# A change to a kernel

A Trainium2 kernel in raw Bass. Each change is traced through the code before it is run; then its result is given, and at the end why.

## The inputs

From the reference program:

~~~python
D_MODEL = 1024
BATCH = 1
SEQ = 512
DEPTH = 1
CTX_LEN = 256
GRID_W = 64
NORM_EPS = 1e-6
RW_HEAD = 64
RW_HEADS = D_MODEL // RW_HEAD
RW_DIM = RW_HEADS * RW_HEAD
RW_DECAY_LORA = 64
RW_AAA_LORA = 64
RW_GATE_LORA = 128
RW_GN_EPS = 64e-5
RW_COLS = 3 * RW_DIM + 2 * RW_DECAY_LORA + 2 * RW_AAA_LORA + RW_GATE_LORA
RW_SPLITS = (RW_DIM, 2 * RW_DIM, 3 * RW_DIM, 3 * RW_DIM + 2 * RW_DECAY_LORA, 3 * RW_DIM + 2 * RW_DECAY_LORA + 2 * RW_AAA_LORA)
SSM_DIM = 2 * D_MODEL
SSM_HEAD = 64
SSM_HEADS = SSM_DIM // SSM_HEAD
SSM_GROUPS = 4
SSM_HPG = SSM_HEADS // SSM_GROUPS
SSM_STATE = 128
SSM_CONV = 5
SSM_CHUNK = 128
SSM_BC = SSM_GROUPS * SSM_STATE
SSM_CONV_DIM = SSM_DIM + 2 * SSM_BC
SSM_COLS = SSM_DIM + SSM_CONV_DIM + 2 * SSM_HEADS
GATE_COLS = 2 * D_MODEL
N_IN = RW_COLS + SSM_COLS + GATE_COLS
IN_SPLITS = (RW_COLS, RW_COLS + SSM_COLS)
N_EXPERTS = 16
EXPERT_FF = 1024
EC_CAPACITY = 2
F32 = jnp.float32
DEPTH_2 = 2
N_MIXERS = 2
N_HGRN_LAYERS = DEPTH_2 // 2
def setup_inputs(seed=0):
    out = dict(first_inputs(seed))
    for name, value in second_inputs(seed + 1).items():
        if name != "x":
            out[name + "_2"] = value
    return out
def setup_inputs(seed=0):
    import zlib
    import numpy as np
    out = dict(_drawn_inputs(seed))
    spreads = {}
    factors = {'norm2_post': 8.0,
     'rw_w2': 3.039,
     'rw_a0': 3.124,
     'rw_ln_w': 6.165,
     'rw_ln_b': 5.531,
     'ssm_conv_b': 2.825,
     'ssm_d': 4.442,
     'ssm_norm': 4.393,
     'ctx_2': 3.279,
     'norm1_g_2': 4.995,
     'norm2_g_2': 2.816,
     'attn_q_gain_2': 8.0,
     'attn_k_gain_2': 8.0,
     'attn_sink_2': 8.0,
     'hgrn_o_gain_2': 8.0,
     'hgrn_lb_logits_2': 6.599,
     'ffn_conv_b_2': 8.0}
    for name, (base, spread) in spreads.items():
        noise = np.random.default_rng([zlib.crc32(name.encode()), seed]).standard_normal(out[name].shape)
        drawn = base * np.exp(spread * noise) if base else spread * noise
        out[name] = jnp.asarray(drawn.astype(out[name].dtype))
    for name, factor in factors.items():
        out[name] = (out[name] * factor).astype(out[name].dtype)
    return out
~~~

## The kernel

This version passes the check below. Parts that the changes do not touch are left out, as marked.

~~~python
from contextlib import ExitStack
import numpy as np
import concourse.bass as bass
from concourse import mybir
F32 = mybir.dt.float32
F32R = mybir.dt.float32r
ALU = mybir.AluOpType
ACT = mybir.ActivationFunctionType
AX = mybir.AxisListType.X
P = 128
BANK = 512
class Stage(ExitStack):
# ... lines 13 to 15 left out
    def sem(self, name):
        self.sems.append(self.nc.alloc_semaphore(name))
        return self.sems[-1]
# ... lines 19 to 26 left out
D = 1024
LAT, CTX = 512, 256
# ... lines 29 to 34 left out
def rwkv(nc, pt, loras, params, edges, consts, ya):
# ... lines 36 to 40 left out
    with Stage(nc) as ctx:
        def sb(n, shape, dt=F32):
            return ctx.enter_context(nc.sbuf_tensor(f"rw_{n}", shape, dt))
        def sem(n):
            return ctx.sem(f"rw_{n}")
# ... lines 46 to 49 left out
        par, col, edge = sb("par", [P, 2, 16]), sb("col", [P, 2, 8]), sb("edge", [P, 8])
        edge_col = sb("edge_col", [P, 4])
        lora_w = sb("lora_w", [P, 2, 3, P])
        ident, blockones, centre = sb("ident", [P, CH]), sb("blockones", [P, CH]), sb("centre", [P, CH])
# ... lines 54 to 57 left out
        work = sb("work", [P, 4, 2, 6, CH + 1])
# ... lines 59 to 71 left out
        big = ctx.enter_context(nc.psum_tensor("rw_big", [P, 8, BANK], F32))
# ... lines 73 to 82 left out
        def split(lv):
            w = 1 << lv
            blocks = [[2 * w, 64 // w]] if w < 64 else []
            return blocks + ([[1, w]] if w > 1 or not blocks else [])
# ... lines 87 to 116 left out
        with nc.Block() as block:
# ... lines 118 to 190 left out
            def _(dve):
# ... lines 192 to 303 left out
                def choose(out, data, lv, first):
                    mask = bass.AP(mask_x, lv * 192 + 64 * first, [[LEVELS * 192, P], [64, 2], [0, 4]] + packed(lv))
                    return dve.copy_predicated(out, mask, data)
# ... lines 307 to 453 left out
            def _(pe):
# ... lines 455 to 535 left out
                def in_halves(b, q, m, lv):
                    part = big[m[0]:m[1], b, q:q + 64]
                    return part if lv in (0, 6) else part.rearrange("p (x w) -> p x w", w=1 << lv)
                def left(i, n):
# ... lines 540 to 670 left out
def ssm(nc, pt, dt_bias, a_log, d_skip, params, consts, u_out):
    with Stage(nc) as ctx:
        def sb(n, shape, dt=F32):
            return ctx.enter_context(nc.sbuf_tensor(f"ss_{n}", shape, dt))
        def sem(n):
            return ctx.sem(f"ss_{n}")
        NG = 4
        ident, tri, ones, one = sb("ident", [P, CH]), sb("tri", [P, 2, CH]), sb("ones", [P, CH]), sb("one", [P, 1])
        ident_r, mask_r = sb("ident_r", [P, CH], F32R), sb("mask_r", [P, 2, 4, CH], F32R)
        bias, alog, skip = sb("bias", [64, 1]), sb("alog", [P, 64]), sb("skip", [P, 32])
        par = sb("par", [P, NG * 6, 8])
# ... lines 682 to 693 left out
        big = ctx.enter_context(nc.psum_tensor("ss_big", [P, 8, 512], F32))
# ... lines 695 to 702 left out
        S = {n: sem(n) for n in names}
# ... lines 704 to 720 left out
        with nc.Block() as block:
            @block.sync
            def _(sp):
                def load_group(g):
# ... lines 725 to 727 left out
                    for a, n, first in ((0, 4, g * 4 + XBC_T), (4, 1, g + XBC_T + 16), (5, 1, g + XBC_T + 20)):
                        sp.dma_start(nat[:, a:a + n, :], pt[first:first + n, :, 0:LAT].rearrange("a p t -> p a t")).then_inc(S["group_in"], 16)
                        sp.dma_start(raw[:, a:a + n, LAT + 4:LAT + 4 + CTX], pt[first:first + n, :, LAT:TOK].rearrange("a p t -> p a t")).then_inc(S["group_in"], 16)
# ... lines 731 to 733 left out
                for dst, src in ((bias[:], dt_bias), (alog[:], a_log), (ident[:], consts["ident"]), (tri[:], consts["tri"]), (ones[:], consts["ones"]),
                                 (skip[:], d_skip), (par[:].rearrange("p (g t) n -> p g t n", g=NG), params.rearrange("g p t n -> p g t n"))):
                    sp.dma_start(dst, src).then_inc(S["const_in"], 16)
# ... lines 737 to 841 left out
            def _(act):
# ... lines 843 to 867 left out
                def y_copy(g, k):
                    c = (2, 1, 3, 0)[k]
                    act.wait_ge(S["tmp_used"], 8 * g + 4 + k + 1)
                    act.copy(ys[:, c], big[:, c, :]).then_inc(S["ys_copied"], 1)
# ... lines 872 to 933 left out
            def _(pool):
                pool.wait_ge(S["kinds_done"], 2)
                for g in range(NG):
                    tok = lambda c: heads(xtok[:, g % 2, 512 * c:512 * c + 512])
                    pool.wait_ge(S["tr_copied"], TURNS * g + 6)
                    for s, (n, d) in enumerate(steps):
# ... lines 940 to 945 left out
                        if s < 4:
                            if 4 * g + s >= 2:
                                pool.wait_ge(S["skip_done"], 4 * g + s - 1)
                            pool.tensor_tensor(heads(xs[:, s % 2]), tok(s), skip[:, GH * g:GH * g + GH].unsqueeze(2).to_broadcast([P, GH, 64]), ALU.mult).then_inc(S["xs_done"], 1)
                        if s == 3:
                            pool.wait_ge(S["tr_copied"], TURNS * g + 7)
                        if n >= 2:
# ... lines 953 to 956 left out
                            for half in range(2):
                                b = 2 * m + half
                                pool.wait_ge(S["exp_done"], b + 1)
                                pool.tensor_tensor(seg[:, b % 4], seg[:, b % 4], cbt[:, g % 2, c].unsqueeze(1).to_broadcast([P, 4, CH]), ALU.mult).then_inc(S["g_done"], 1)
            @block.tensor
            def _(pe):
# ... lines 963 to 1009 left out
                for g in range(NG):
                    more = g + 1 < NG
                    pe.wait_ge(S["tr_copied"], TURNS * g + TURNS)
                    for s, (n, d) in enumerate(steps):
# ... lines 1014 to 1020 left out
                        if s in (2, 3):
                            if g and s == 2:
                                pe.wait_ge(S["out_done"], g)
                            for t in (2 * s - 4, 2 * s - 3):
                                pe.wait_ge(S["xs_done"], 4 * g + t + 1)
                                pe.matmul(big[:, t, :], ident[:], xs[:, t % 2], start=True, stop=False).then_inc(S["skip_done"], 1)
# ... lines 1027 to 1029 left out
                        if n >= 2:
# ... lines 1031 to 1039 left out
                            for half in range(2):
# ... lines 1041 to 1046 left out
                                if 2 * j + half + 2 < 16:
                                    cum_rows(g, 2 * j + half + 2)
                                if more and s >= 10:
                                    turn(g + 1, 3 * (s - 10) + 1 + half)
                            pe.wait_ge(S["tmp_done"], m + 1)
                            pe.matmul(big[:, c, :], ident[:], tmp[:, m % 2], start=False, stop=j >= 4).then_inc(S["tmp_used"], 1)
# ... lines 1053 to 1056 left out
                    for t in range(4):
                        for c in range(4):
                            last = pe.transpose(big[:, t, c * CH:(c + 1) * CH], ys[:, c, t * CH:(t + 1) * CH], ident[:])
                        last.then_inc(S["ty_ready"], 1)
KD = D // P
def silu_columns(nc, name, c_in, c_out):
    with Stage(nc) as ctx:
        n = c_in.shape[1]
        c = ctx.enter_context(nc.sbuf_tensor(f"{name}_c", [P, n], F32))
        s = ctx.enter_context(nc.sbuf_tensor(f"{name}_s", [P, n], F32))
# ... lines 1067 to 1071 left out
                sp.wait_ge(done, 2)
                sp.dma_start(c_out, c[:]).then_inc(moved, 16)
                sp.wait_ge(moved, 32)
            @block.scalar
            def _(act):
                act.wait_ge(moved, 16)
                act.activation(s[:], c[:], ACT.Sigmoid).then_inc(done, 1)
            @block.vector
            def _(dve):
                dve.wait_ge(done, 1)
                dve.tensor_tensor(c[:], c[:], s[:], ALU.mult).then_inc(done, 1)
# ... lines 1083 to 1113 stand in the diff
            "up_ready", "act_done", "hid_done", "turned_ready", "turned_done", "down_ready", "ye_done"))
        back_ready, back_done = sem("back_ready"), sem("back_done")
# ... lines 1116 to 1128 stand in the diff
                for e in range(N_EXP):
                    for kh in range(2):
                        if e:
                            sp.wait_ge(up_ready, 2 * e + kh - 1)
                        load(w13[kh][:, 0], w1, e, kh, w13_in[kh])
                        load(w13[kh][:, 1], w3, e, kh, w13_in[kh])
# ... lines 1135 to 1157 stand in the diff
                last.then_inc(S["rows_ready"], 1)
                pe.wait_ge(S["slots_done"], 1)
# ... lines 1160 to 1204 stand in the diff
                    pe.wait_ge(turned_done, e + 1)
                    if e >= 2:
                        pe.wait_ge(ye_done, 2 * (e - 1))
                    for kh in range(2):
                        pe.wait_ge(w2_in[kh], e * 32 + 32)
                        for k in range(KH):
                            for half in range(2):
                                last = pe.matmul(big[64 * half:64 * half + 64, 6 + par, :], hid_t[:, k, kh], w2s[kh][:, half, k],
# ... lines 1213 to 1235 stand in the diff
                    for half in range(2):
                        act.copy(ye[64 * par:64 * par + 64, pair % 2, half * 512:half * 512 + 512], big[64 * half:64 * half + 64, 6 + par, :]).then_inc(ye_done, 1)
# ... lines 1238 to 1243 stand in the diff
                dve.drain()
                dve.tensor_tensor(aff[:], logits, mx[:].unsqueeze(2).to_broadcast([P, 4, N_EXP]), ALU.subtract)
                dve.drain().then_inc(S["maxed"], 1)
                dve.wait_ge(S["exped"], 1)
                dve.tensor_reduce(mx[:], aff[:], AX, ALU.add)
                dve.drain()
                dve.reciprocal(mx[:], mx[:])
                dve.drain()
                dve.tensor_tensor(aff[:], aff[:], mx[:].unsqueeze(2).to_broadcast([P, 4, N_EXP]), ALU.mult)
                dve.drain().then_inc(S["aff_done"], 1)
                dve.wait_ge(S["rows_ready"], 1)
                dve.tensor_copy(work[:, 0], big[0:N_EXP, 1, :])
                for r in range(8):
                    dve.drain()
                    dve.max(out=top[:, r], in_=work[:, 0])
                    dve.drain()
                    dve.match_replace(out=work[:, 0], in_to_replace=top[:, r], in_values=work[:, 0], imm_value=-1.0)
                dve.drain()
                dve.tensor_scalar(work[:, 1], work[:, 0], 0.0, None, ALU.is_lt)
                dve.drain()
                dve.tensor_tensor_scan(work[:, 2], ones[:], work[:, 1], 0.0, ALU.mult, ALU.add)
# ... lines 1265 to 1284 stand in the diff
                        dve.wait_ge(back_ready, n + 1)
                        bank = big[:, back_bank(e, i), :]
                        if pair:
                            dve.tensor_tensor(res[:, d], res[:, d], bank, ALU.add).then_inc(back_done, 1)
                        else:
                            dve.tensor_copy(res[:, d], bank).then_inc(back_done, 1)
                for e in range(N_EXP):
                    par, pair = e % 2, e // 2
                    dve.wait_ge(act_done, e + 1)
                    dve.tensor_tensor(sg[:], sg[:], big[:, 2 * par, :], ALU.mult)
                    dve.drain()
                    if e:
                        dve.wait_ge(turned_ready, e)
# ... lines 1298 to 1318 stand in the diff
ATT_SCALE = HD ** -0.5
def attention(nc, qkv, sinks, gains, consts, o_out):
    GROUPS, BLOCKS = 4, 6
    PLAN = [("pair", n) for n in range(3)] + [("sums_q", 0), ("sums_k", 0)] + [("pair", n) for n in range(3, 7)] + [("turn", 0)] + [("pair", n) for n in range(7, 12)]
    slots = [("sums_q", 0, 0), ("sums_k", 0, 0), ("turn", 0, 0)]
    for grp in range(GROUPS):
        for kind, n in PLAN:
            if kind == "pair":
                slots.append((kind, grp, n))
            elif grp + 1 < GROUPS:
                slots.append((kind, grp + 1, 0))
    PAIRS = 12
    N_PAIRS = GROUPS * PAIRS
    with Stage(nc) as ctx:
        def sb(n, shape, dt=F32):
            return ctx.enter_context(nc.sbuf_tensor(f"at_{n}", shape, dt))
        ident, blockones, turn = sb("ident", [P, CH]), sb("blockones", [P, CH]), sb("turn", [P, CH])
# ... lines 1336 to 1346 left out
        big = ctx.enter_context(nc.psum_tensor("at_big", [P, 8, 512], F32))
        flat = big[:].rearrange("p b n -> p (b n)")
        T_BANK, O_BANK = 6, 7
        S = {n: ctx.sem(f"at_{n}") for n in (
            "first_in const_in eps_done head_in0 head_in1 consts_done squares sums_ready rstd_logs rstd_done vt_copied normed turn_ready cos_done roped shared_done scores maxed exped den_done scaled "
            "pt_ready pt_copied pt_copied_act pv_ready o_copied stored0 stored1").split()}
# ... lines 1353 to 1391 left out
        with nc.Block() as block:
            @block.sync
            def _(sp):
                def load(g):
                    if g >= 2:
                        sp.wait_ge(S["scores"], PAIRS * (g - 1))
                    sp.dma_start(x[:, g % 2, 0:2], qkv[g * 256:(g + 1) * 256, :].rearrange("(a p) t -> p a t", p=P)).then_inc(S[f"head_in{g % 2}"], 16)
                    for half in range(2):
                        sp.dma_start(x[64 * half:64 * half + 64, g % 2, 2], qkv[1024 + g * 64:1088 + g * 64, :]).then_inc(S[f"head_in{g % 2}"], 16)
                    sp.dma_start(v[:, g % 2], qkv[1280 + g * 64:1344 + g * 64, :]).then_inc(S[f"head_in{g % 2}"], 16)
                load(0)
                for dst, src in ((blockones[:], consts["blockones"]), (ident[:], consts["ident"]), (gain[:], gains), (turn[:], consts["turn"])):
                    sp.dma_start(dst, src).then_inc(S["first_in"], 16)
                for dst, src in ((cos[:], consts["cos"]), (sin[:], consts["sin"]), (mask[:], consts["window"]), (sink[:], sinks)):
                    sp.dma_start(dst, src).then_inc(S["const_in"], 16)
                load(1)
                for g in range(GROUPS):
                    if g + 2 < GROUPS:
                        load(g + 2)
                    sp.wait_ge(S["o_copied"], PAIRS * (g + 1))
                    sp.dma_start(o_out[g * 256:(g + 1) * 256, :].rearrange("(a p) t -> p a t", p=P), o[:, g % 2]).then_inc(S[f"stored{g % 2}"], 16)
                for half in range(2):
                    sp.wait_ge(S[f"stored{half}"], 8 * GROUPS)
            @block.vector
            def _(dve):
# ... lines 1417 to 1437 left out
                def maxima(s):
# ... lines 1439 to 1445 left out
                    dve.drain().then_inc(S["maxed"], 1)
                def denominators(s):
                    dve.wait_ge(S["exped"], index(s) + 1)
# ... lines 1449 to 1478 left out
            def _(act):
# ... lines 1480 to 1485 left out
                def logs(s):
# ... lines 1487 to 1493 left out
                    act.copy(vt[:, g % 2].rearrange("p c n -> p (c n)"), region(s, 1024, 1408)).then_inc(S["vt_copied"], 1)
# ... lines 1495 to 1497 left out
                def exponentials(s):
                    n = index(s)
                    act.wait_ge(S["maxed"], n + 1)
# ... lines 1501 to 1505 left out
                    act.drain().then_inc(S["exped"], 1)
                def copy_turned(s):
# ... lines 1508 to 1510 left out
                    act.copy(pt_s[:, n % 2, tiles[0] * CH:(tiles[-1] + 1) * CH], big[:, T_BANK, 0:len(tiles) * CH]).then_inc(S["pt_copied_act"], 1)
                def outputs(s):
# ... lines 1513 to 1518 left out
                    act.copy(o[:, g % 2, a, b * CH:(b + 1) * CH], big[:, O_BANK, 0:CH]).then_inc(S["o_copied"], 1)
# ... lines 1520 to 1533 left out
            def _(pool):
                def cosines(g):
                    pool.wait_ge(S["normed"], g + 1)
                    pool.wait_ge(S["consts_done"], 1)
                    pool.tensor_tensor(rstd[:, :, 0:LAT], x[:, g % 2, :, 0:LAT], cos[:].unsqueeze(1).to_broadcast([P, 3, LAT]), ALU.mult).then_inc(S["cos_done"], 1)
                def scale(s):
                    w = width(pair_of(s)[1])
                    pool.wait_ge(S["den_done"], index(s) + 1)
                    for h in range(2):
                        pool.tensor_tensor(probs(s)[:, h], probs(s)[:, h], stat(s, 10 + h, 11 + h).to_broadcast([P, w]), ALU.mult).then_inc(S["scaled"], 1)
# ... lines 1544 to 1551 left out
            def _(pe):
                def set_free(s):
# ... lines 1554 to 1556 left out
                    if k == "pair":
                        pe.wait_ge(S["exped"], index(s) + 1)
# ... lines 1559 to 1582 left out
                def scores(s):
# ... lines 1584 to 1589 left out
                    def product(h, lo_col, hi_col, key, first):
                        half = slice(64 * h, 64 * h + 64)
# ... lines 1592 to 1666 left out
def raw_and_low(ctx, name, shape):
    with ctx.nc.sbuf_tensor(f"{name}_raw", shape, F32) as raw:
        pass
    return raw, ctx.enter_context(ctx.nc.sbuf_tensor(f"{name}_lo", shape, F32R))
class WeightUnits:
    def __init__(self, ctx, name, units, slots, size):
        nc = ctx.nc
        self.units, self.slots = units, slots
        self.w_hi = [ctx.enter_context(nc.sbuf_tensor(f"{name}_w_hi{s}", [P, size], F32R)) for s in range(slots)]
        self.w_raw, self.w_lo = zip(*(raw_and_low(ctx, f"{name}_w{s}", [P, size]) for s in range(slots)))
        self.loaded = [ctx.sem(f"{name}_w_loaded{s}") for s in range(slots)]
# ... lines 1678 to 1707 left out
def ffn_chain(nc, name, tokens, o_in, w_o, x_in, up, conv, down, x_out, gate_mod, first, second, tail=()):
# ... lines 1709 to 1719 left out
    for w, dst, toks in tail:
# ... lines 1721 to 1723 left out
    with Stage(nc) as ctx:
        def sb(n, shape, dt=F32):
            return ctx.enter_context(nc.sbuf_tensor(f"{name}_{n}", shape, dt))
        def sem(n):
            return ctx.sem(f"{name}_{n}")
# ... lines 1729 to 1744 left out
        loaded, mods_done = sem("loaded"), sem("mods_done")
# ... lines 1746 to 1985 left out
    def __init__(self, ctx, name, count, sq, rstd, sums, ones, eps, on_pe=False):
# ... lines 1987 to 2024 left out
def merge_chain(nc, name, ya, w_a, yb, b_gain, w_b, gates, w_out, x_in, x_out, h_out, mods, post, gain, ones_in):
# ... lines 2026 to 2032 left out
    with Stage(nc) as ctx:
        def sb(n, shape, dt=F32):
            return ctx.enter_context(nc.sbuf_tensor(f"{name}_{n}", shape, dt))
        def sem(n):
            return ctx.sem(f"{name}_{n}")
# ... lines 2038 to 2058 left out
        ga_in, loaded, x_in_done = sem("ga_in"), sem("loaded"), sem("x_in")
# ... lines 2060 to 2243 left out
        sb = lambda n, shape: ctx.enter_context(nc.sbuf_tensor(f"{name}_{n}", shape, F32))
# ... lines 2245 to 2273 left out
def norm_chain(nc, name, tokens, x_in, x_out, mods, kinds, gain, shift, scale, ones_in, tail, post=None, rows=None):
    spans = [(0, LAT)] + ([(LAT, TOK)] if tokens > LAT else [])
    units, outs = [], []
    for w_t, dst, toks in tail:
# ... lines 2278 to 2280 left out
    with Stage(nc) as ctx:
        def sb(n, shape, dt=F32):
            return ctx.enter_context(nc.sbuf_tensor(f"{name}_{n}", shape, dt))
        def sem(n):
            return ctx.sem(f"{name}_{n}")
# ... lines 2286 to 2299 left out
        loaded, consts_done, x_done, scaled, shifted, h_ready, out_free = (sem(n) for n in (
# ... lines 2301 to 2304 left out
        consts = [(mod[:, 1, 0:kinds].rearrange("p k s -> p (k s)"), mods[0][:, 0:2 * kinds]),
# ... lines 2306 to 2311 left out
        if rows is not None:
# ... lines 2313 to 2315 left out
            for j, (_, _, toks) in enumerate(outs):
                used += toks
                first = made
# ... lines 2319 to 2478 left out
HG = 8
F_T, I_T, Q_T, G_T = 0, 16, 24, 32
HALVES = (64, 32, 16, 8, 4, 2, 1)
def hgrn(nc, hp, lb_logits, gain, consts, out):
    LEVELS = 7
    ORDER = ((4, 5, 0, 1, 2, 3), (5, 4, 3, 2, 1, 0))
    with Stage(nc) as ctx:
        def sb(n, shape, dt=F32):
            return ctx.enter_context(nc.sbuf_tensor(f"hg_{n}", shape, dt))
        def sem(n):
            return ctx.sem(f"hg_{n}")
        ident, ones = sb("ident", [P, CH]), sb("ones", [P, CH])
        span_raw, span = sb("span_raw", [P, 2, 9, CH]), sb("span", [P, 2, 9, CH], F32R)
        mask_x = sb("mask_x", [P, LEVELS, 3, 64], mybir.dt.uint8)
        logits, lb, gains, eps = sb("logits", [P, 2, HG]), sb("lb", [P, 3, HG]), sb("gains", [P, 1]), sb("eps", [P, 1])
# ... lines 2494 to 2505 left out
        big = ctx.enter_context(nc.psum_tensor("hg_big", [P, 8, BANK], F32))
# ... lines 2507 to 2514 left out
        lm_done, pair_ready, sel_done = (sem(n) for n in ("lm_done", "pair_ready", "sel_done"))
        o_ready, o_copied, sum_ready, rstd_done, out_done, stored = (sem(n) for n in ("o_ready", "o_copied", "sum_ready", "rstd_done", "out_done", "stored"))
        FILLS, PAIRS = 12, 8
# ... lines 2518 to 2535 left out
        with nc.Block() as block:
# ... lines 2537 to 2639 left out
            def _(dve):
# ... lines 2641 to 2643 left out
                dve.tensor_tensor(lb[:, 1], logits[:, 1], logits[:, 0], ALU.subtract).then_inc(lb_ready, 1)
# ... lines 2645 to 2656 left out
                def low(i):
                    for n in range(3):
                        dve.wait_ge(hi_done, 3 * i + n + 1)
                        part = slice(4 * n, 4 * n + 4)
                        dve.tensor_tensor(g_lo[:, part], big[:, n].rearrange("p (c n) -> p c n", n=CH), g_hi[:, part].bitcast(F32), ALU.subtract).then_inc(lo_done, 1)
# ... lines 2662 to 2673 left out
                def weigh(i, n):
                    s, lv = i % 2, level_of(n)
                    part = lev[:, s, :, lv].rearrange("p d c n -> p d (c n)")
# ... lines 2677 to 2681 left out
                def choose(i, n):
                    dve.wait_ge(pair_ready, PAIRS * i + n + 1)
                    b = 4 + n % 2
                    if n == 0:
                        if i:
                            dve.wait_ge(o_ready, i)
                        dve.tensor_tensor(a[:], big[:, b].rearrange("p (c n) -> p c n", n=CH), ident[:].unsqueeze(1).to_broadcast([P, 4, CH]), ALU.mult).then_inc(sel_done, 1)
                        return
                    lv = level_of(n)
                    dst = bass.AP(a, 0, [[4 * CH, P], [1 << lv, 2], [CH, 4]] + blocks(lv))
                    mask = bass.AP(mask_x, lv * 192, [[LEVELS * 192, P], [64, 2], [0, 4]] + packed(lv))
                    data = bass.AP(big, b * BANK, [[8 * BANK, P], [256, 2], [64, 4]] + packed(lv))
                    dve.drain()
                    dve.copy_predicated(dst, mask, data).then_inc(sel_done, 1)
# ... lines 2696 to 2742 left out
            def _(pe):
# ... lines 2744 to 2775 left out
                def turn(i, n):
# ... lines 2777 to 2786 left out
                    for m in range((4, 4, 4, 4, 2)[n]):
                        if n < 3:
                            d, c = divmod(4 * n + m, 6)
                            src = kd[:, d, c]
                        else:
                            c = 4 * (n - 3) + m
                            src = v[:, i % 2, c * CH:(c + 1) * CH]
                        last = pe.transpose(big[:, 6 + n % 2, m * CH:(m + 1) * CH], src, ident[:])
                    last.then_inc(tr_ready, 1)
                def pair(i, n):
# ... lines 2797 to 2799 left out
                    if PAIRS * i + n >= 2:
                        pe.wait_ge(sel_done, PAIRS * i + n - 1)
                    if n == 0:
                        pe.wait_ge(kq_done, i + 1)
                        for c in range(4):
                            part = slice(c * CH, (c + 1) * CH)
# ... lines 2806 to 2829 left out
                def outputs(i):
                    pe.wait_ge(st_done, 5 * i + 5)
                    pe.wait_ge(sel_done, PAIRS * i + PAIRS)
# ... lines 2833 to 2838 left out
                def total(i):
                    pe.wait_ge(o_copied, i + 1)
                    pe.wait_ge(sel_done, PAIRS * i + PAIRS)
# ... lines 2842 to 2866 left out
def modulation(nc, name, w, cond, consts, out, groups):
    QUARTERS, COLS = 4, 4
    SLOTS = 2
    with Stage(nc) as ctx:
        sb = lambda n, shape: ctx.enter_context(nc.sbuf_tensor(f"{name}_{n}", shape, F32))
        sem = lambda n: ctx.sem(f"{name}_{n}")
        w_slot = [sb(f"w{s}", [P, KD, BANK]) for s in range(SLOTS)]
        x, ident, fold = sb("x", [P, KD, 2]), sb("ident", [P, P]), sb("fold", [P, 2])
# ... lines 2875 to 2882 left out
        def each(eng, step, first=0):
# ... lines 2884 to 2886 left out
        with nc.Block() as block:
            @block.sync
            def _(sp):
# ... lines 2890 to 2895 left out
                sp.dma_start(ident[:], consts["ident"]).then_inc(x_loaded, 16)
# ... lines 2897 to 2920 left out
            def _(act):
                act.sem_inc(sums_ready, 2)
                act.sem_inc(turned_ready, 2)
                def copy_sums(g, s, i):
                    act.wait_ge(acc_ready, g + 1)
                    act.wait_ge(turned_ready, g + 1)
                    act.copy(sums[s][:], acc[s][:]).then_inc(sums_ready, 1)
# ... lines 2928 to 2944 left out
def shape_constants():
    f=np.float32
    eye=np.eye(P,dtype=f)
# ... lines 2948 to 2951 left out
    def level(k):
        blk,half=2<<k,1<<k
        return ((a//blk==b//blk)&(a%blk<half)&(b%blk>=half)).astype(f)
# ... lines 2955 to 2957 left out
    c["ident"]=eye
# ... lines 2959 to 2966 left out
    for i in range(P):
        if i%32<16: turn[i+16,i]=-1
        else: turn[i-16,i]=1
    c["turn"]=turn
    dy=[level(k) for k in range(6,-1,-1)]
    c["pairs"]=np.stack([np.stack(dy+[eye],1),np.stack([m.T for m in dy]+[eye],1)],1)
    inv=(np.float32(10000.0)**(-np.arange(16,dtype=f)/np.float32(16))).astype(f)
    t=np.arange(512)
    pos=np.where((np.arange(P)[:,None]%64)<32,(t//64)[None],(t%64)[None]).astype(f)
    ang=pos*inv[np.arange(P)%16][:,None]
    c["cos"],c["sin"]=np.cos(ang),np.sin(ang)
# ... lines 2978 to 2983 stand in the diff
        mid=(b//(2<<k))*(2<<k)+(1<<k)
        fwd.append(np.where(b>=mid,(a>=mid)&(a<=b),(a>b)&(a<mid)))
        bwd.append(np.where(b>=mid,(a>=mid)&(a<b),(a>=b)&(a<mid)))
    c["spans"]=np.ascontiguousarray(np.stack([np.stack(fwd+[a<=b,a>b],1),np.stack(bwd+[a>=b,a<b],1)],1),f)
    row,q=np.arange(P)[:,None],np.arange(64)[None]
    same=[(row//(2<<k)==q//(1<<k)) for k in range(7)]
    second=[(row%(2<<k)>=(1<<k)) for k in range(7)]
    c["mask_x"]=np.ascontiguousarray(np.stack([np.stack([s&t,s&~t,s&t],1) for s,t in zip(same,second)],1),np.uint8)
    return c
SHIFT1, SCALE1, GATE1, SHIFT2, SCALE2, GATE2 = (KD * n for n in range(6))
FF = 2816
def program(nc, a, out):
    def scratch(name, shape):
        return nc.dram_tensor(name, shape, F32).ap()
# ... lines 2998 to 3003 left out
    h = scratch("h", [D, TOK])
    pt = scratch("pt", [84, P, TOK])
    ya, yb_raw = scratch("ya", [KD, P, LAT]), scratch("yb_raw", [16, P, LAT])
    x1, moe_out = scratch("x1", [D, LAT]), scratch("moe", [D, LAT])
    x2, x4 = scratch("x2", [D, TOK]), scratch("x4", [D, TOK])
    qkv, att = scratch("qkv", [1536, TOK]), scratch("att", [D, TOK])
# ... lines 3010 to 3015 left out
    first, second, second_ctx = (0, 0), (1, 0), (2, 1)
    mod_blocks = [(b, [first]) for b in range(32)] + [(32 + b, [second, second_ctx] if b < 64 else [second]) for b in range(96)]
# ... lines 3018 to 3037 left out
def layouts(i):
# ... lines 3039 to 3063 left out
    part = lambda first, n: w[:, first:first + n]
# ... lines 3065 to 3108 left out
~~~

## The check

Each version is built for the chip and then run in the instruction-level simulator with its race detector on. The run must end, and the outputs must be finite and agree with the reference within bounds. A version can fail by a data race, a semaphore race, a deadlock, NaN or inf, wrong values, a read of memory that it has not written, or a refusal by the build. The simulator fills memory that was never written with NaN and refuses most reads of bytes that still belong to an earlier tile.

## Change 1, to the kernel above

~~~diff
--- before.py
+++ after.py
@@ -1083,31 +1083,35 @@
 N_EXP, CAP = 16, 64
 def moe(nc, h_in, router, w1, w3, w2, consts, out):
     KH = KD // 2
+    PAIRS = N_EXP // 2
     with Stage(nc) as ctx:
-        def sb(n, shape):
-            return ctx.enter_context(nc.sbuf_tensor(f"ex_{n}", shape, F32))
+        def sb(n, shape, dt=F32):
+            return ctx.enter_context(nc.sbuf_tensor(f"ex_{n}", shape, dt))
         def sem(n):
             return ctx.sem(f"ex_{n}")
-        ht, htok = sb("ht", [P, KD, LAT]), sb("htok", [P, 4, D])
+        def over(n, shape, dt, first):
+            return nc.alloc_sbuf_tensor_at(f"ex_{n}", shape, dt, offset=first)
+        ht_at = -(-nc.sbuf_base // 32) * 32
+        ht = sb("ht", [P, KD, LAT])
+        lo_at = ht_at + KD * LAT * 4
+        htok_lo, htok_hi = sb("htok_lo", [P, 4, D], F32R), sb("htok_hi", [P, 4, D], F32R)
+        onehot, sel = over("onehot", [P, 2, 4, 512], F32R, ht_at), over("sel", [P, PAIRS, LAT], F32, lo_at)
         wr, ident = sb("wr", [P, KD, N_EXP]), sb("ident", [P, P])
-        slots = sb("slots", [P, CAP])
-        aff, mx, work = sb("aff", [P, 4, N_EXP]), sb("mx", [P, 4]), sb("work", [N_EXP, 3, LAT])
+        pick, slots, slot_of = sb("pick", [N_EXP, PAIRS, P]), sb("slots", [P, CAP]), sb("slot_of", [P, 1])
+        aff, mx, work = sb("aff", [P, 4, N_EXP]), sb("mx", [P, 4]), sb("work", [N_EXP, 4, LAT])
         top = sb("top", [N_EXP, 8, 8])
         ones = sb("ones", [N_EXP, LAT])
         slot_t = sb("slot_t", [P, 4, N_EXP])
-        xe, sel = sb("xe", [P, KD, N_EXP * CAP]), sb("sel", [P, KD, LAT])
-        xe_now = [sb(f"xe_now{s}", [P, KD, CAP]) for s in range(2)]
+        xe = sb("xe", [P, KD, N_EXP * CAP])
         w13 = [sb(f"w13_{s}", [P, 2, 2, KH, 512]) for s in range(2)]
         w2s = [sb(f"w2_{s}", [P, 2, KH, 512]) for s in range(2)]
-        onehot, weighted = (w2s[s][:].rearrange("p h k n -> p (h k n)").rearrange("p (t n) -> p t n", t=4) for s in range(2))
         sg, hid = sb("sg", [P, 512]), sb("hid", [P, 512])
         hid_t = sb("hid_t", [P, KH, 2, CAP])
         ye = sb("ye", [P, 2, D])
         res = ht
         big = ctx.enter_context(nc.psum_tensor("ex_big", [P, 8, 512], F32))
         S = {n: ctx.sem(f"ro_{n}") for n in (
-            "loaded logits maxed exped aff_done rows_ready slots_done cols_ready hot_done weighted_done ht_ready ht_copied xe_ready xe_copied sel_ready sel_copied").split()}
-        xe_ready = sem("xe_ready")
+            "loaded ht_in logits maxed exped aff_done rows_ready rows_copied slots_done cols_ready hot_done ht_ready ht_copied ht_split xe_ready xe_copied sel_ready sel_done").split()}
         w13_in = [sem(f"w13_in{s}") for s in range(2)]
         w2_in = [sem(f"w2_in{s}") for s in range(2)]
         up_ready, act_done, hid_done, turned_ready, turned_done, down_ready, ye_done = (sem(n) for n in (
@@ -1116,13 +1120,16 @@
         stored = sem("stored")
         def back_bank(e, i):
             return (4 + (e + 1) % 2, 6 + e % 2)[i % 2]
+        def gather_bank(n):
+            return 4 + n % 2 if n < KD else back_bank((n - KD) // 4, n)
         with nc.Block() as block:
             @block.sync
             def _(sp):
+                sp.dma_start(ident[:], consts["ident"]).then_inc(S["loaded"], 16)
                 sp.dma_start(wr[:], router.rearrange("(k p) e -> p k e", p=P)).then_inc(S["loaded"], 16)
-                sp.dma_start(ident[:], consts["ident"]).then_inc(S["loaded"], 16)
-                sp.dma_start(slots[:], consts["slots"]).then_inc(S["loaded"], 16)
-                sp.dma_start(ht[:], h_in[:, 0:LAT].rearrange("(k p) t -> p k t", p=P)).then_inc(S["loaded"], 16)
+                sp.dma_start(ht[:], h_in[:, 0:LAT].rearrange("(k p) t -> p k t", p=P)).then_inc(S["ht_in"], 16)
+                for dst, src in ((slots[:], consts["slots"]), (slot_of[:], consts["slot_of"]), (pick[:], consts["pick"])):
+                    sp.dma_start(dst, src).then_inc(S["loaded"], 16)
                 def load(slot, w, e, kh, done):
                     for half in range(2):
                         sp.dma_start(slot[:, half], w[e, half, :, kh * KH:(kh + 1) * KH]).then_inc(done, 16)
@@ -1135,23 +1142,22 @@
                     for kh in range(2):
                         if e:
                             sp.wait_ge(down_ready, 2 * e + kh - 1)
-                        elif kh == 0:
-                            sp.wait_ge(S["sel_copied"], 8)
                         load(w2s[kh], w2, e, kh, w2_in[kh])
             @block.tensor
             def _(pe):
-                pe.wait_ge(S["loaded"], 64)
+                pe.wait_ge(S["loaded"], 80)
+                pe.wait_ge(S["ht_in"], 16)
+                for n in range(8):
+                    t, half = n // 2, n % 2
+                    if n >= 6:
+                        pe.wait_ge(S["ht_split"], n - 5)
+                    for q in range(4):
+                        last = pe.transpose(big[:, 2 + n % 6, q * P:(q + 1) * P], ht[:, 4 * half + q, t * P:(t + 1) * P], ident[:])
+                    last.then_inc(S["ht_ready"], 1)
                 for t in range(4):
                     for k in range(KD):
                         last = pe.matmul(big[:, 0, t * 16:t * 16 + 16], ht[:, k, t * P:(t + 1) * P], wr[:, k], start=(k == 0), stop=(k == KD - 1))
                 last.then_inc(S["logits"], 1)
-                for n in range(8):
-                    t, half = n // 2, n % 2
-                    if n >= 2:
-                        pe.wait_ge(S["ht_copied"], n - 1)
-                    for q in range(4):
-                        last = pe.transpose(big[:, 2 + n % 2, q * P:(q + 1) * P], ht[:, 4 * half + q, t * P:(t + 1) * P], ident[:])
-                    last.then_inc(S["ht_ready"], 1)
                 pe.wait_ge(S["aff_done"], 1)
                 for t in range(4):
                     last = pe.transpose(big[0:N_EXP, 1, t * P:(t + 1) * P], aff[:, t], ident[:])
@@ -1160,45 +1166,56 @@
                 for t in range(4):
                     last = pe.transpose(big[:, 0, t * 16:t * 16 + 16], work[:, 2, t * P:(t + 1) * P], ident[0:N_EXP, 0:N_EXP])
                 last.then_inc(S["cols_ready"], 1)
-                pe.wait_ge(S["ht_copied"], 8)
-                pe.wait_ge(S["hot_done"], 1)
-                for n in range(16):
-                    k, half = n // 2, n % 2
+                pe.wait_ge(S["ht_split"], 8)
+                def gather(n):
+                    half, k = n // KD, n % KD
+                    if k == 0:
+                        pe.wait_ge(S["hot_done"], half + 1)
                     if n >= 2:
                         pe.wait_ge(S["xe_copied"], n - 1)
                     for t in range(4):
-                        last = pe.matmul(big[:, 4 + n % 2, :], htok[:, t, k * P:(k + 1) * P], onehot[:, t, half * 512:half * 512 + 512], start=(t == 0), stop=(t == 3))
+                        for part in (htok_hi, htok_lo):
+                            last = pe.matmul(big[:, gather_bank(n), :], part[:, t, k * P:(k + 1) * P], onehot[:, half, t], start=(t == 0 and part is htok_hi), stop=(t == 3 and part is htok_lo))
                     last.then_inc(S["xe_ready"], 1)
-                pe.wait_ge(S["weighted_done"], 1)
-                for n in range(8):
-                    if n >= 2:
-                        pe.wait_ge(S["sel_copied"], n - 1)
-                    for t in range(4):
-                        last = pe.transpose(big[:, 6 + n % 2, t * P:(t + 1) * P], weighted[:, t, n * P:(n + 1) * P], ident[:])
-                    last.then_inc(S["sel_ready"], 1)
+                def choose(e, pair):
+                    pe.matmul(big[:, back_bank(e, 0), :], pick[:, pair], work[:, 2], start=True, stop=True)
+                    pe.matmul(big[:, back_bank(e, 1), :], pick[:, pair], work[:, 3], start=True, stop=True).then_inc(S["sel_ready"], 1)
                 def bring_back(e, pair, ds):
                     for i, d in enumerate(ds):
                         n = KD * pair + d
                         if n >= 2:
                             pe.wait_ge(back_done, n - 1)
                         pe.matmul(big[:, back_bank(e, i), :], ye[:, pair % 2, d * P:(d + 1) * P], sel[:, pair], start=True, stop=True).then_inc(back_ready, 1)
+                for n in range(KD):
+                    gather(n)
                 for e in range(N_EXP):
                     par, pair = e % 2, e // 2
-                    pe.wait_ge(xe_ready, e + 1)
+                    if e == 0:
+                        pe.wait_ge(S["xe_copied"], KD)
+                    if e == KD:
+                        pe.wait_ge(S["xe_copied"], 2 * KD)
                     for kh in range(2):
                         pe.wait_ge(w13_in[kh], e * 64 + 64)
                         for k in range(KH):
                             for m in range(2):
                                 for half in range(2):
-                                    last = pe.matmul(big[64 * half:64 * half + 64, 2 * par + m, :], xe_now[par][:, kh * KH + k],
+                                    last = pe.matmul(big[64 * half:64 * half + 64, 2 * par + m, :], xe[:, kh * KH + k, e * CAP:(e + 1) * CAP],
                                                      w13[kh][:, m, half, k], start=(kh == 0 and k == 0), stop=(kh == 1 and k == KH - 1))
                         last.then_inc(up_ready, 1)
                     if pair:
-                        pe.wait_ge(S["sel_copied"], 8)
                         pe.wait_ge(ye_done, 4 * pair)
+                        pe.wait_ge(S["sel_done"], pair)
                         bring_back(e, pair - 1, range(4 * par, 4 * par + 4))
                         pe.wait_ge(back_done, KD * (pair - 1) + 4 * par + 4)
+                    else:
+                        for n in range(KD + 4 * e, KD + 4 * e + 4):
+                            gather(n)
+                        pe.wait_ge(S["xe_copied"], KD + 4 * e + 4)
+                    if par:
+                        choose(e, pair)
                     pe.wait_ge(hid_done, e + 1)
+                    if par:
+                        pe.wait_ge(S["sel_done"], pair + 1)
                     for j in range(KH):
                         last = pe.transpose(big[:, 4 + par, j * P:(j + 1) * P], hid[:, j * P:(j + 1) * P], ident[:])
                     last.then_inc(turned_ready, 1)
@@ -1213,23 +1230,31 @@
                                                  start=(kh == 0 and k == 0), stop=(kh == 1 and k == KH - 1))
                         last.then_inc(down_ready, 1)
                 pe.wait_ge(ye_done, 2 * N_EXP)
-                bring_back(N_EXP, N_EXP // 2 - 1, range(KD))
+                bring_back(N_EXP, PAIRS - 1, range(KD))
             @block.scalar
             def _(act):
+                for n in range(8):
+                    act.wait_ge(S["ht_ready"], n + 1)
+                    act.copy(htok_hi[:, n // 2, (n % 2) * 512:(n % 2) * 512 + 512], big[:, 2 + n % 6, :]).then_inc(S["ht_copied"], 1)
                 act.wait_ge(S["maxed"], 1)
                 act.activation(aff[:], aff[:], ACT.Exp).then_inc(S["exped"], 1)
-                for n in range(8):
-                    act.wait_ge(S["ht_ready"], n + 1)
-                    act.copy(htok[:, n // 2, (n % 2) * 512:(n % 2) * 512 + 512], big[:, 2 + n % 2, :]).then_inc(S["ht_copied"], 1)
-                for n in range(16):
+                act.wait_ge(S["rows_ready"], 1)
+                act.copy(work[:, 3], big[0:N_EXP, 1, :]).then_inc(S["rows_copied"], 1)
+                def gathered(n):
+                    half, k = n // KD, n % KD
                     act.wait_ge(S["xe_ready"], n + 1)
-                    act.copy(xe[:, n // 2, (n % 2) * 512:(n % 2) * 512 + 512], big[:, 4 + n % 2, :]).then_inc(S["xe_copied"], 1)
+                    act.copy(xe[:, k, half * 512:half * 512 + 512], big[:, gather_bank(n), :]).then_inc(S["xe_copied"], 1)
+                for n in range(KD):
+                    gathered(n)
                 for e in range(N_EXP):
                     par, pair = e % 2, e // 2
                     act.wait_ge(up_ready, 2 * e + 2)
                     if e:
                         act.wait_ge(hid_done, e)
                     act.activation(sg[:], big[:, 2 * par, :], ACT.Sigmoid).then_inc(act_done, 1)
+                    if pair == 0:
+                        for n in range(KD + 4 * e, KD + 4 * e + 4):
+                            gathered(n)
                     act.wait_ge(down_ready, 2 * e + 2)
                     if pair >= 2:
                         act.wait_ge(back_ready, KD * (pair - 1))
@@ -1238,6 +1263,10 @@
             @block.vector
             def _(dve):
                 dve.memset(ones[:], 1.0)
+                for n in range(8):
+                    dve.wait_ge(S["ht_copied"], n + 1)
+                    part = (slice(None), n // 2, slice((n % 2) * 512, (n % 2) * 512 + 512))
+                    dve.tensor_tensor(htok_lo[part], big[:, 2 + n % 6, :], htok_hi[part].bitcast(F32), ALU.subtract).then_inc(S["ht_split"], 1)
                 dve.wait_ge(S["logits"], 1)
                 logits = big[:, 0, 0:64].rearrange("p (t e) -> p t e", e=N_EXP)
                 dve.tensor_reduce(mx[:], logits, AX, ALU.max)
@@ -1265,20 +1294,20 @@
                 dve.drain()
                 dve.tensor_tensor(work[:, 2], work[:, 2], work[:, 1], ALU.mult)
                 dve.drain().then_inc(S["slots_done"], 1)
+                dve.wait_ge(S["rows_copied"], 1)
                 dve.wait_ge(S["cols_ready"], 1)
                 dve.tensor_copy(slot_t[:], big[:, 0, 0:64].rearrange("p (t e) -> p t e", e=N_EXP))
                 dve.drain()
-                for t in range(4):
-                    dve.tensor_tensor(onehot[:, t].rearrange("p (e c) -> p e c", c=CAP), slot_t[:, t].unsqueeze(2).to_broadcast([P, N_EXP, CAP]),
-                                      slots[:].unsqueeze(1).to_broadcast([P, N_EXP, CAP]), ALU.is_equal)
-                dve.drain().then_inc(S["hot_done"], 1)
-                for t in range(4):
-                    dve.tensor_tensor(weighted[:, t].rearrange("p (e c) -> p e c", c=CAP), onehot[:, t].rearrange("p (e c) -> p e c", c=CAP),
-                                      aff[:, t].unsqueeze(2).to_broadcast([P, N_EXP, CAP]), ALU.mult)
-                dve.drain().then_inc(S["weighted_done"], 1)
-                for n in range(8):
-                    dve.wait_ge(S["sel_ready"], n + 1)
-                    dve.tensor_copy(sel[:, n], big[:, 6 + n % 2, :]).then_inc(S["sel_copied"], 1)
+                for half in range(2):
+                    for t in range(4):
+                        last = dve.tensor_tensor(onehot[:, half, t].rearrange("p (e c) -> p e c", c=CAP), slot_t[:, t, 8 * half:8 * half + 8].unsqueeze(2).to_broadcast([P, 8, CAP]),
+                                                 slots[:].unsqueeze(1).to_broadcast([P, 8, CAP]), ALU.is_equal)
+                    last.then_inc(S["hot_done"], 1)
+                def chosen(e, pair):
+                    dve.wait_ge(S["sel_ready"], pair + 1)
+                    dve.tensor_scalar(sel[:, pair], big[:, back_bank(e, 0), :], slot_of[:, 0:1], None, ALU.is_equal)
+                    dve.drain()
+                    dve.tensor_tensor(sel[:, pair], sel[:, pair], big[:, back_bank(e, 1), :], ALU.mult).then_inc(S["sel_done"], 1)
                 def add_back(e, pair, ds):
                     for i, d in enumerate(ds):
                         n = KD * pair + d
@@ -1298,21 +1327,18 @@
                     dve.tensor_tensor(hid[:], sg[:], big[:, 2 * par + 1, :], ALU.mult).then_inc(hid_done, 1)
                     if pair:
                         add_back(e, pair - 1, range(4 * par, 4 * par + 4))
+                    if par:
+                        chosen(e, pair)
                     dve.wait_ge(turned_ready, e + 1)
                     if e:
                         dve.wait_ge(down_ready, 2 * e)
                     dve.tensor_copy(hid_t[:].rearrange("p k h c -> p (k h c)"), big[:, 4 + par, :]).then_inc(turned_done, 1)
                 dve.drain()
-                add_back(N_EXP, N_EXP // 2 - 1, range(KD))
+                add_back(N_EXP, PAIRS - 1, range(KD))
             @block.gpsimd
             def _(pool):
-                pool.wait_ge(S["xe_copied"], 16)
-                for e in range(N_EXP):
-                    if e >= 2:
-                        pool.wait_ge(up_ready, 2 * (e - 1))
-                    pool.tensor_copy(xe_now[e % 2][:], xe[:, :, e * CAP:(e + 1) * CAP]).then_inc(xe_ready, 1)
                 for d in range(0, KD, 2):
-                    pool.wait_ge(back_done, KD * (N_EXP // 2 - 1) + d + 2)
+                    pool.wait_ge(back_done, KD * (PAIRS - 1) + d + 2)
                     pool.dma_start(out[d * P:(d + 2) * P, :].rearrange("(k p) t -> p k t", p=P), res[:, d:d + 2]).then_inc(stored, 16)
                 pool.wait_ge(stored, 16 * KD // 2)
 HQ, HD = 16, 64
@@ -2978,6 +3004,8 @@
     q,k=np.indices((P,3*CH)); k=k-CH
     c["window"]=np.where(np.abs(q-k)<=CH,0.0,-1e30)
     c["slots"]=np.broadcast_to(np.arange(1,65,dtype=f),(P,64))
+    c["slot_of"]=(np.arange(P,dtype=f)%64+1)[:,None]
+    c["pick"]=np.repeat(np.eye(16,dtype=f),64,axis=1).reshape(16,8,P)
     c={k:np.ascontiguousarray(v,f) for k,v in c.items()}
     fwd,bwd=[],[]
     for k in range(7):
~~~

### Trace

1. The diff in order.
- Buffers: `htok` becomes `htok_lo`/`htok_hi` (F32R). `onehot` is laid over `ht` and `sel` over `htok_lo`. `pick` and `slot_of` are new, `work` gets a fourth row, and `xe_now` and `weighted` go.
- Semaphores: `ht_in`, `rows_copied`, `ht_split` and `sel_done` come in; the two `xe_ready` become one.
- SP: `loaded` now counts 80, `ht` uses `ht_in`, and the w2 wait on `sel_copied` goes.
- PE: `ht` is transposed over banks 2 to 7, `gather` runs in two halves, `choose` is new, and `xe` is read directly.
- ACT: hi copies, a copy of bank 1 into `work[:, 3]`, and `gathered`.
- DVE: lo parts, one-hots by half, and `chosen`.
- Pool: the `xe_now` copies go.
- Constants: `slot_of` and `pick`.

2. Space, bytes per partition. Three 16384 buffers make 49152; `wr` and `ident` 1024; `pick` 4096; `slots`, `slot_of`, `aff` and `mx` 576; `work` 8192; `top`, `ones` and `slot_t` 2560; `xe` 32768; `w13` 65536; `w2s` 32768; `sg` and `hid` 4096; `hid_t` 2048; `ye` 8192. The total is 211008. The Trainium skill's SBUF page leaves about 208 KiB, or 212992, so 1984 bytes remain. It fits unless the base is larger than that, and the base is not printed.

3. Overlays. `onehot` is 2*4*512*4 = 16384 bytes, exactly `ht`. `sel` is 8*512*4 = 16384, exactly `htok_lo`, which starts at `ht_at + KD * LAT * 4`. Can `onehot` overwrite `ht` too early? DVE writes it after `cols_ready`, and PE reaches that after the transposes and the router product. Can `res` overwrite `onehot` too early? The first `add_back` is at e=2 behind `back_ready`, after PE waited for `xe_copied` 16. Can `sel` overwrite `htok_lo` too early? The first `chosen` waits `sel_ready` 1, which PE issues at e=1 after `xe_copied` 8+4+4 = 16. All three are ordered.

4. Loads. `loaded` collects `ident`, `wr`, `slots`, `slot_of` and `pick`: 5*16 = 80, matching `pe.wait_ge(S["loaded"], 80)`. DVE reads `slot_of` only downstream of PE's increments. `w2s` no longer holds one-hots, so e=0 needs no wait.

5. The split of `ht`. Transposes n=0..5 take banks 2..7. n=6 takes bank 2 after `ht_split` 1, and n=7 takes bank 3 after 2. ACT copies bank 2+n%6 and increments `ht_copied`; DVE waits n+1 before subtracting from the same bank. Those two readers are ordered by the data. The operands are one PSUM input and one SBUF input, which is legal for VectorE.

6. Gather. n=0..7 alternate banks 4 and 5, freed by `ht_split` 8. n=8..11 use `back_bank(0, n)`, banks 5 and 6; n=12..15 use banks 4 and 7. n=8 waits `xe_copied` 7; n=10 waits 9, which ACT gives after the sigmoid of e=0, and its `up_ready` 2 is already sent. PE then waits 12 before bank 4 is turned and bank 6 takes the down product. At e=1, n=12 waits 11 and the end waits 16. There is no cycle. The half-1 wait is `hot_done` 2, which DVE gives without help from PE.

7. Direct `xe`. Expert e reads columns 64e..64e+63; half 0 covers experts 0 to 7, and e=8 waits 16. Layout and waits agree. The removed Pool copies guarded only `xe_now`.

8. `choose`. `pick` column 128*pair+p selects expert 2*pair + p//64; `slot_of` is p%64+1, matching slots 1..64. At e=1 the banks are 4 and 7; at e=3 they are 4 and 7 after `back_done` 8. DVE compares, drains and multiplies by the affinity; PE waits `sel_done` pair+1 before the transpose and the down product into bank 7. `bring_back` waits `sel_done` pair. The value equals the old weighted one-hot transposed, so wrong values are not indicated.

9. Are the four one-hot writes covered by the last increment? VectorE is strict FIFO, so the final `hot_done` stands behind the earlier three.

10. The fourth row of `work`. PE sends `rows_ready` once, after filling `big[0:N_EXP, 1, :]`. ACT runs `act.wait_ge(S["rows_ready"], 1)` and `act.copy(work[:, 3], big[0:N_EXP, 1, :])`. DVE runs `dve.wait_ge(S["rows_ready"], 1)` and `dve.tensor_copy(work[:, 0], big[0:N_EXP, 1, :])`. Does anything order the two? `rows_copied` is awaited by DVE only much later, just before `cols_ready`. ACT waits on nothing DVE raises after `aff_done`. The destinations differ, but both sources are bank 1, partitions 0 to 15: one bank and one quadrant.

11. Will they overlap? ACT's previous work ends with `exped`, before `aff_done`, and DVE has just drained; both engines stand idle at the same threshold. Each reads 512 columns from the same moment. The Trainium skill's PSUM page says ScalarE and VectorE reads of one bank and quadrant at once raise `PSUM_COLLISION`, reads against reads included, and return wrong data. The old code had one reader here. The later `rows_copied` wait protects only PE's reuse of bank 1 and its read of `work[:, 3]`.

12. Remaining places. `add_back` at even e uses banks 5 and 6, and ACT's copy of the previous expert, which is done before `act_done` lets DVE go on, used bank 7; at odd e it uses 4 and 7 against bank 6. Those are disjoint. Pool's final stores follow `back_done` unchanged in count.

13. Weighing. Space is tight but fits, and the overlays, counts and values close. The one open place is the unordered pair of reads of bank 1, met on every schedule where both engines sit waiting. The expected failure is a PSUM bank conflict there; the doubt is whether the detector counts two reads.

Verdict before the run: it fails with a data race (chance of passing: 42 in 100).

### Result

The version failed with a data race.

~~~text
PsumBankConflict: PSUM bank conflict (core 0): Activation READ(ex_big) and the earlier DVE READ(ex_big) both use PSUM bank 1, partitions 0-31, and nothing orders them: the earlier instruction is DVE instruction #2105 and engine Activation is only synchronized with DVE instructions through #2104.
Prior Instruction I-25664 : DVE TensorCopy wait:S[ro_rows_ready]>=1 out=[dt.float32@ex_work_set:[[2048, 16], [1, 512]]] in=[dt.float32@ex_big_set+512:[[4096, 16], [1, 512]]] 
Current Instruction I-25492 : ACT TensorCopy wait:S[ro_rows_ready]>=1 out=[dt.float32@ex_work_set+1536:[[2048, 16], [1, 512]]] in=[dt.float32@ex_big_set+512:[[4096, 16], [1, 512]]]  update:S[ro_rows_copied]++1
~~~

## Trying a fix

Step 10 found it: DVE #2105 copies bank 1 into `work[:, 0]`, ACT copies it into `work[:, 3]`, both on `rows_ready`; ACT knows DVE only through #2104. Waiting for `rows_copied` before the DVE read supplies the order without a new semaphore.

~~~diff
--- before.py
+++ after.py
@@ -1282,4 +1282,5 @@
                 dve.drain().then_inc(S["aff_done"], 1)
                 dve.wait_ge(S["rows_ready"], 1)
+                dve.wait_ge(S["rows_copied"], 1)
                 dve.tensor_copy(work[:, 0], big[0:N_EXP, 1, :])
                 for r in range(8):
@@ -1295,5 +1296,4 @@
                 dve.tensor_tensor(work[:, 2], work[:, 2], work[:, 1], ALU.mult)
                 dve.drain().then_inc(S["slots_done"], 1)
-                dve.wait_ge(S["rows_copied"], 1)
                 dve.wait_ge(S["cols_ready"], 1)
                 dve.tensor_copy(slot_t[:], big[:, 0, 0:64].rearrange("p (t e) -> p t e", e=N_EXP))
~~~

ACT's read of bank 1 now completes before DVE's begins. ACT needs only `exped` work and `rows_ready`, both already past, so no cycle arises. `slots_done` follows the moved wait, so PE's read of `work[:, 3]` stays covered. No count or space changes. The remaining doubt is a later fault in the gather, the overlays or `choose`, which the first stop could have hidden; their waits recount as sound. Chance of passing: 86 in 100.

The patched version passed the check.

The run confirms the cause, and the check reports no second fault behind it; the patched version was not run on a chip. The patch cures the fault: the two reads of bank 1 now follow one another, and DVE's ranking starts after ACT's copy. It gives up only the overlap of those copies. DVE's kept wait for `rows_ready` is implied by the moved one and is harmless. The printed code shows no other place to mend.

## Why change 1 failed

The deciding rule is on the Trainium skill's PSUM page: two engines on one bank and quadrant must be ordered, even when both only read. Before change 1, DVE was the only reader of bank 1, so `rows_ready` alone was enough.

A chip would be harmed where the reads overlap, which is likely because one increment releases both. This pair itself is not run on a chip.

The trace in hindsight. The forecast of the trace was right, by the real cause. Steps 10 and 11 decided it, and both hold. The recount agrees: 211008 bytes, leaving 1984 of 212992; `loaded` at 5*16 = 80; gather banks 5 and 6, then 4 and 7. The result settles the doubt in step 13: the detector does count two reads. The unprinted base in step 2 is settled as well, since the program was built. The lines that steps 3 to 9 and 12 examine stand unchanged in the patched version, which passed.

To carry over. When a change adds a second engine's copy out of the same quadrant of a PSUM bank, check that one read waits for the other; on trn2 two reads of one bank and quadrant collide too if they overlap in time, and a wait placed after both does not order them.
